# A change to a kernel

A Trainium2 kernel in raw Bass. Each change is traced through the code before it is run; then its result is given, and at the end why.

## The inputs

From the reference program:

~~~python
D_MODEL = 1024
BATCH = 1
SEQ = 1024
DEPTH = 1
DEC_BATCH = 1
DEC_SEQ = 64
PAST_LEN = 512
CHUNK = 64
HEAD_DIM = 64
WINDOW = 128
BAND_CHUNKS = WINDOW // CHUNK
N_HEADS_A = 8
N_KV_A = 2
GROUP_A = N_HEADS_A // N_KV_A
N_HEADS_B = 8
N_BUCKETS = 32
MAX_DISTANCE = 128
Q_BLOCK = 128
D_FF = 2816
PLE_DIM = 256
EPS = 1e-6
NEG = -1e30
A_WIDTH = N_HEADS_A * HEAD_DIM
B_WIDTH = N_HEADS_B * HEAD_DIM
IN_WIDTHS = (A_WIDTH, N_KV_A * HEAD_DIM, N_KV_A * HEAD_DIM, B_WIDTH, B_WIDTH, B_WIDTH, N_HEADS_B)
IN_WIDTH = sum(IN_WIDTHS)
kernel_name = 'chunk_streaming_swa_fox_hybrid_step'
~~~

The reference program's inputs, by name, type and shape:

~~~text
x_prompt: float32 [1, 1024, 1024]
x_sample: float32 [1, 64, 1024]
cache_a_k: float32 [1, 1, 128, 2, 64]
cache_a_v: float32 [1, 1, 128, 2, 64]
cache_b_k: float32 [1, 1, 512, 8, 64]
cache_b_v: float32 [1, 1, 512, 8, 64]
cache_b_logf: float32 [1, 1, 512, 8]
p_prompt: float32 [1, 1, 1024, 256]
p_sample: float32 [1, 1, 64, 256]
ffn1_norm: float32 [1, 1024]
ffn1_w_in: float32 [1, 1024, 5632]
ffn1_w_out: float32 [1, 2816, 1024]
mix_norm: float32 [1, 1024]
w_in: float32 [1, 1024, 2312]
b_forget: float32 [1, 8]
q_norm_a: float32 [1, 64]
k_norm_a: float32 [1, 64]
q_norm_b: float32 [1, 64]
k_norm_b: float32 [1, 64]
sink_a: float32 [1, 8]
rel_bias: float32 [32, 8]
w_branch_a: float32 [1, 512, 1024]
w_branch_b: float32 [1, 512, 1024]
w_branch_gate: float32 [1, 1024, 2048]
w_out: float32 [1, 1024, 1024]
ffn2_norm: float32 [1, 1024]
ffn2_w_in: float32 [1, 1024, 5632]
ffn2_w_out: float32 [1, 2816, 1024]
ple_norm: float32 [1, 1024]
w_ple_gate: float32 [1, 1024, 1024]
w_ple_proj: float32 [1, 256, 1024]
~~~

## The kernel

This version passes the check below. Parts that the changes do not touch are left out, as marked.

~~~python
from contextlib import ExitStack
import itertools
import math
import numpy as np
import concourse.bass as bass
from concourse import mybir
F32 = mybir.dt.float32
F32R = mybir.dt.float32r
ALU = mybir.AluOpType
ACT = mybir.ActivationFunctionType
AX = mybir.AxisListType
P = 128
D_MODEL, D_FF, PLE_DIM = 1024, 2816, 256
SEQ, DEC, PAST, WINDOW = 1024, 64, 512, 128
TOK = SEQ + DEC
# ... lines 16 to 19 left out
KD = D_MODEL // P
CH = [(0, 364), (364, 364), (728, 360)]
# ... lines 22 to 30 left out
W_RING = 3
WARM_UP = 14
FINAL_SPLITS = {0: 1, 12: 2, 18: 3}
STAT_STEPS = {2: (0, 1), 3: (2,)}
U_FFN = FF_GROUPS * 6
E_GROUP = 4 * NCH + 8 * NCH
E_FFN = FF_GROUPS * E_GROUP
U_MIX = 3 + PAIRS + 3 * PAIRS
E_MIX = 2 * NCH
U_MERGE, S_MERGE, E_MERGE = 8 * 4, 6 * 4, 4 * (2 * 4 * NCH + 8 * NCH)
FFN1 = dict(u=0, s=0, e=0)
MIX = dict(u=U_FFN, s=U_FFN, e=E_FFN)
MERGE = dict(u=MIX["u"] + U_MIX, s=MIX["s"] + U_MIX, e=MIX["e"] + E_MIX - 2 * NCH)
FFN2 = dict(u=MERGE["u"] + U_MERGE, s=MERGE["s"] + S_MERGE, e=MERGE["e"] + E_MERGE)
PLE = dict(u=FFN2["u"] + U_FFN, s=FFN2["s"] + U_FFN, e=FFN2["e"] + E_FFN)
N_UNITS = PLE["u"] + 10
H_FFN = FF_GROUPS * 2 * NCH
H_MERGE = KD * NCH
MIX_UNITS = [("ka", 0, 1), ("va", 0, 2), ("qa", 0, 3), ("f", 0, 0), ("qa", 1, 4), ("qa", 2, 5), ("kb", 0, 8),
             ("qa", 3, 6), ("qb", 0, 7), ("vb", 0, 9)]
for _p in range(1, PAIRS):
    MIX_UNITS += [("qb", _p, 7 + 3 * _p), ("kb", _p, 8 + 3 * _p), ("vb", _p, 9 + 3 * _p)]
# ... lines 53 to 58 stand in the diff
        for bs in ((0, 1), (2, 3), (4, 5), (6, 7), (QB,)):
            parts, values = [], []
            for i, b in enumerate(bs):
                at = 256 * i
                if b == QB:
                    keys = [("cache", 0, WINDOW, 0), ("new", SEQ, DEC, WINDOW)]
                    vals = [("cache", 0, P, 0), ("new", QB, DEC, P)]
                elif b == 0:
                    keys, vals = [("new", 0, P, 0)], [("new", 0, P, 0)]
                else:
                    keys = [("new", (b - 1) * P, 2 * P, at)]
                    vals = [("new", b - 1, P, at), ("new", b, P, at + P)]
                parts.append(dict(b=b, at=at, width=sum(k[2] for k in keys), keys=keys, bias0=P if b == 0 else 0,
                                  ocol=0 if b == QB else (b % 4) * P))
                values += [(i, v, n == 0, n == len(vals) - 1) for n, v in enumerate(vals)]
            items.append(dict(branch="a", pair=t, tile=t, rows=DEC if bs[0] == QB else P, parts=parts, values=values,
                              opens=bs[0] in (0, 4, QB), first=True, last=True, diagonal=False,
                              out={3: (0, 512), 7: (512, 512), QB: (SEQ, DEC)}.get(bs[-1])))
    for p in range(PAIRS):
        for b in (7, 6, 5, 4, 3, 2, 1, 0, QB):
            total = KEYS_S if b == QB else (b + 1) * P
            for k0 in range(0, total, 512):
# ... lines 81 to 83 left out
                n_blocks, last = (w + P - 1) // P, k0 + w == total
                values = [(0, ("cache", j, P, j * P) if cache else ("new", QB if b == QB else k0 // P + j, min(w, P), j * P),
                           k0 == j == 0, last and j == n_blocks - 1) for j in range(n_blocks)]
                part = dict(b=b, at=0, width=w, keys=[(src, col, w, 0)], f0=k0, ocol=0 if b == QB else (b % 4) * P)
                items.append(dict(branch="b", pair=p, tile=PAIRS + p, rows=DEC if b == QB else P, parts=[part],
                                  values=values, opens=b in (7, 3, QB) and k0 == 0, first=k0 == 0, last=last,
                                  diagonal=last, total=total,
                                  out={4: (512, 512), 0: (0, 512), QB: (SEQ, DEC)}.get(b) if last else None))
# ... lines 92 to 102 left out
ROUNDS = list(itertools.accumulate(it["last"] for it in ITEMS))
MASKS = list(itertools.accumulate(it["branch"] == "b" and it["diagonal"] for it in ITEMS))
N_EVACS = EVACS[-1]
def take_table():
    done, total = [], 0
    for slot in range(N_SLOTS):
        if slot < DENSE:
            goal = PRODUCTS * (slot + 1)
        elif slot < DENSE + FIRST_B:
            goal = PRODUCTS * DENSE + 6 * NCH * PRODUCTS * (slot - DENSE + 1) // FIRST_B
        else:
            per, n = 3 * NCH * PRODUCTS, min(slot - DENSE - FIRST_B + 1, 3 * ITEMS_B)
            goal = PRODUCTS * DENSE + 6 * NCH * PRODUCTS + per * n // ITEMS_B
            gates = min(max(slot - DENSE - FIRST_B + 1 - 3 * ITEMS_B, 0), ITEMS_B)
            goal += 2 * NCH * PRODUCTS * gates // ITEMS_B
# ... lines 118 to 120 left out
N_CHUNKS = NCH * (len(MIX_UNITS) - 2)
assert TAKEN[-1] == N_CHUNKS * PRODUCTS
def slot_of(product):
    return next(slot for slot in range(N_SLOTS) if TAKEN[slot] > product)
CHUNK_END = [slot_of((x + 1) * PRODUCTS - 1) for x in range(N_CHUNKS)]
CHUNKS_AT = {slot: [x for x in range(N_CHUNKS) if CHUNK_END[x] == slot] for slot in range(N_SLOTS)}
UNIT_START = {n: slot_of(NCH * (n - 2) * PRODUCTS) for n in range(2, len(MIX_UNITS))}
UNIT_END = {n: CHUNK_END[NCH * (n - 2) + NCH - 1] for n in range(2, len(MIX_UNITS))}
def stat_table():
    uses, normed, slot = {}, [], -1
    def use(ready, what):
        nonlocal slot
        slot = max(ready, slot + 1)
# ... lines 134 to 140 left out
    for n, (kind, pair, _) in enumerate(MIX_UNITS):
        if n >= 2 and kind[0] in "qk":
            for c in range(NCH):
                sums(n, c, CHUNK_END[NCH * (n - 2) + c] + 1)
        if kind[0] == "v" and n >= 2 or n == 2:
# ... lines 146 to 150 left out
ST_AT, NORMED, TURNED = stat_table()
# ... lines 152 to 155 left out
def norm_needed(g):
    it = ITEMS[g]
    need = 0
    for part in it["parts"]:
        q_end = min(part["b"] * P + it["rows"], TOK)
        k_end = max([col + width for src, col, width, _ in part["keys"] if src == "new"], default=0)
        for kind, end in (("q" + it["branch"], q_end), ("k" + it["branch"], k_end)):
            n = UNIT_OF[kind, 0 if kind == "ka" else it["pair"]]
# ... lines 164 to 176 left out
Q_SIDE = {n: pair % 2 for n, (kind, pair, _) in enumerate(MIX_UNITS) if kind[0] == "q"}
K_SIDE = {n: 0 if kind == "ka" else 1 - pair % 2 for n, (kind, pair, _) in enumerate(MIX_UNITS) if kind[0] == "k"}
V_SIDE = {n: 1 if kind == "va" else pair % 2 for n, (kind, pair, _) in enumerate(MIX_UNITS) if kind[0] == "v"}
for _n, _side in Q_SIDE.items():
    if _n > 2 and (MIX_UNITS[_n][0], MIX_UNITS[_n][1]) != ("qa", 1):
        _kind, _pair, _ = MIX_UNITS[_n]
# ... lines 183 to 185 left out
class At:
    def __init__(self, base, step=0, i=0):
        self.base, self.step, self.i = base, step, i
    def __add__(self, k):
        return At(self.base + k, self.step, self.i)
    def __sub__(self, k):
        return self + (-k)
    def times(self, k):
        return At(self.base * k, self.step * k, self.i)
    def over(self, k):
        assert self.step % k == 0
        return At(self.base // k, self.step // k, self.i)
    def mod(self, k):
        assert self.step % k == 0
        return self.base % k
    @property
    def v(self):
        return self.base + self.i * self.step if self.step else self.base
def build(nc, x_t, w_units, gains, head_gains, b_forget, sinks, rel_table, constants,
          cache_ak, cache_av, cache_bk, cache_bv, cache_logf, ple_t,
          y_out, ka_out, va_out, kb_out, vb_out, logf_out):
    with ExitStack() as ctx:
        def sem(name):
            return ctx.enter_context(nc.semaphore(name))
# ... lines 210 to 215 left out
        def tensor(name, shape, at=None, dt=F32):
            n = 4 * int(np.prod(shape[1:]))
            if at is None:
                at = place(n)
            return nc.alloc_sbuf_tensor_at(name, list(shape), dt, offset=at), (at + n + 31) // 32 * 32
        x_at = place(4 * KD * TOK)
        x, _ = tensor("x", [P, KD, TOK], x_at)
        h_hi, _ = tensor("h_hi", [P, KD, TOK], dt=F32R)
        h_lo, _ = tensor("h_lo", [P, KD, TOK], dt=F32R)
        w_at = place(4 * W_RING * 1024)
        w_raw, _ = tensor("w_raw", [P, W_RING, 1024], w_at)
        w_lo, _ = tensor("w_lo", [P, W_RING, 1024], w_at, F32R)
        w_hi, _ = tensor("w_hi", [P, W_RING, 1024], dt=F32R)
        hid_at = place(4 * 4 * TOK)
        hid0_hi, hid_next = tensor("hid0_hi", [P, 2, TOK], hid_at, F32R)
        hid0_lo, _ = tensor("hid0_lo", [P, 2, TOK], hid_next, F32R)
        pre_at = place(4 * 2 * TOK)
        pre, pre_next = tensor("pre", [P, TOK], pre_at)
        sig, _ = tensor("sig", [P, TOK], pre_next)
        up_at = place(4 * 4 * CW)
        up, nxt = tensor("up", [P, 2, CW], up_at)
        prod, _ = tensor("prod", [P, 2, CW], nxt)
        o_at = place(4 * 8 * TOK)
        hid1_hi, nxt = tensor("hid1_hi", [P, 2, TOK], o_at, F32R)
        hid1_lo, nxt = tensor("hid1_lo", [P, 2, TOK], nxt, F32R)
        sumsq, nxt = tensor("sumsq", [P, TOK], nxt)
        ple_raw, _ = tensor("ple_raw", [P, 2, TOK], nxt)
        ple_gate, _ = tensor("ple_gate", [P, 4, TOK], o_at)
        onehot, nxt1 = tensor("onehot", [N_BUCKETS, REL], o_at)
        table, nxt1 = tensor("table", [N_BUCKETS, 8], nxt1)
        table_rel, nxt1 = tensor("table_rel", [8, REL], nxt1)
        o_tile = [o_at + 4 * TOK * k for k in range(8)]
        f_cum, nxt = tensor("f_cum", [8, FROW], o_tile[1])
# ... lines 249 to 255 stand in the diff
        square_at = place(4 * 6 * CW)
        square, root_at = tensor("square", [P, 3, CW], square_at)
        root, nxt = tensor("root", [P, TOK], root_at)
        assert nxt <= square_at + 4 * 6 * CW
        head_sq, _ = tensor("head_sq", [P, 2, CW], square_at)
        y, nxt = tensor("y", [P, 2, CW], square_at + 4 * 2 * CW)
        y_sq, _ = tensor("y_sq", [P, 2, CW], square_at + 4 * 4 * CW)
        rstd, _ = tensor("rstd", [P, TOK])
        consts, _ = tensor("consts", [P, 3 * P])
        ones, _ = tensor("ones", [P, P])
        gain, _ = tensor("gain", [P, 4 * KD])
        head_gain, _ = tensor("head_gain", [P, 4])
        eps, _ = tensor("eps", [P, 1])
        b_f, _ = tensor("b_f", [8, 1])
        eps_root, _ = tensor("eps_root", [P, 1])
        f_off, _ = tensor("f_off", [8, 1])
        sink, _ = tensor("sink", [P, PAIRS, 4])
        neg_sink, _ = tensor("neg_sink", [P, PAIRS, 4])
        neg_top, _ = tensor("neg_top", [P, 4, 4])
        row_sum, _ = tensor("row_sum", [P, 4, 4])
        sink_exp, _ = tensor("sink_exp", [P, 4, 4])
        row_inv, _ = tensor("row_inv", [P, 4, 4])
# ... lines 278 to 285 left out
        squares, _ = tensor("squares", [P, 3, TOK], hid_at)
        q0, nxt = tensor("q0", [P, TOK], hid_at)
        k0, nxt = tensor("k0", [P, TOK], nxt)
        k1, nxt = tensor("k1", [P, TOK], nxt)
# ... lines 290 to 296 left out
        v_t, nxt = tensor("v_t", [P, TOK], up_at)
        v_samp0, nxt = tensor("v_samp0", [DEC, P], nxt)
        assert nxt <= up_at + 4 * 4 * CW
        q_side, k_side = (q0, q1), (k0, k1)
# ... lines 301 to 304 left out
        x_saved_dram = nc.dram_tensor("x_saved", [KD, P, TOK], F32, kind="Internal").ap()
        f_dram = nc.dram_tensor("f_cumulative", [8, FROW], F32, kind="Internal").ap()
        rel_dram = nc.dram_tensor("rel_by_position", [8, REL], F32, kind="Internal").ap()
        rows_dram = nc.dram_tensor("rel_rows", [8, P, REL], F32, kind="Internal").ap()
# ... lines 309 to 314 left out
        w_in = [sem(f"w_in{k}") for k in range(W_RING)]
        w_hi_done = sem("w_hi_done")
        w_lo_done = sem("w_lo_done")
# ... lines 318 to 322 left out
        h_hi_done = sem("h_hi_done")
        h_lo_done = sem("h_lo_done")
        stat_full = sem("stat_full")
        root_done = sem("root_done")
        rstd_done = sem("rstd_done")
        sig_done = sem("sig_done")
        gated = sem("gated")
        prod_done = sem("prod_done")
        hid_hi_done = sem("hid_hi_done")
        hid_lo_done = sem("hid_lo_done")
        table_full = sem("table_full")
        table_done = sem("table_done")
        table_out = sem("table_out")
        pr_full = sem("pr_full")
        pr_free = sem("pr_free")
        head_sq_done = sem("head_sq_done")
        head_sum_full = sem("head_sum_full")
        y_ready = sem("y_ready")
        head_sum_read = sem("head_sum_read")
        refined = sem("refined")
        normed = sem("normed")
# ... lines 344 to 349 stand in the diff
        bias_saved = sem("bias_saved")
        bias_in = [sem("bias_in0"), sem("bias_in1")]
        sink_in = sem("sink_in")
        bias_ready = sem("bias_ready")
        acache_in = sem("acache_in")
        bk_in = sem("bk_in")
        bv_in = sem("bv_in")
        fkeys_in = sem("fkeys_in")
        fsamp_in = sem("fsamp_in")
        kv_out = sem("kv_out")
        x_saved = sem("x_saved_done")
        x_back = sem("x_back")
        score_full = sem("score_full")
        score_read = sem("score_read")
        mask_done = sem("mask_done")
        neg_sink_done = sem("neg_sink_done")
        sink_sum = sem("sink_sum")
        exp_done = sem("exp_done")
        den_done = sem("den_done")
        inv_done = sem("inv_done")
        probs_done = sem("probs_done")
# ... lines 371 to 382 left out
        def load_unit(sp, u):
            if u.base >= W_RING:
                sp.wait_ge(w_used, (u - (W_RING - 1)).v)
                plain_wait(sp)
            slot, at = u.mod(W_RING), u.base
            if MIX["u"] <= at < MERGE["u"]:
                at = MIX["u"] + MIX_UNITS[at - MIX["u"]][2]
            src = w_units[bass.ds(u.v, 1), :, :] if u.step else w_units[at:at + 1, :, :]
            sp.dma_start(w_raw[:, slot, :], src.rearrange("a p n -> (a p) n")).then_inc(w_in[slot], 16)
        def landed(u):
            return ((u - u.mod(W_RING)).over(W_RING) + 1).times(16).v
        def split_hi(act, u, s):
            slot = u.mod(W_RING)
            act.wait_ge(w_in[slot], landed(u))
            act.activation(w_hi[:, slot, :], w_raw[:, slot, :], ACT.Copy).then_inc(w_hi_done, 1)
        def split_lo(dve, u, s):
            slot = u.mod(W_RING)
            dve.wait_ge(w_hi_done, (s + 1).v)
            dve.tensor_tensor(w_lo[:, slot, :], w_raw[:, slot, :], w_hi[:, slot, :].bitcast(F32),
                              ALU.subtract).then_inc(w_lo_done, 1)
# ... lines 403 to 420 left out
        def _(pe):
            def three(out, w_cols, u, hi, lo, first, last, then=None):
                slot = u.mod(W_RING)
                for n, (w, m) in enumerate(((w_hi, hi), (w_hi, lo), (w_lo, hi))):
                    mm = pe.matmul(out, w[:, slot, w_cols], m, start=first and n == 0, stop=last and n == 2)
# ... lines 426 to 431 left out
            def unit(u, s, e):
                pe.wait_ge(w_lo_done, (s + 1).v)
                then = w_used
                for c, (c0, n) in enumerate(CH):
                    free_bank(e + c)
                    for k in range(KD):
                        mm = three(psum[:, (e + c).mod(BANKS), 0:n], slice(k * P, (k + 1) * P), u,
                                   h_hi[:, k, c0:c0 + n], h_lo[:, k, c0:c0 + n], k == 0, k == KD - 1, then)
                        then = None
                    mm.then_inc(psum_full, 1)
            def unit_pair(u, s, e, norm):
                for k in range(KD):
# ... lines 444 to 448 left out
                    for j in range(2):
                        if k == 0:
                            pe.wait_ge(w_lo_done, (s + j + 1).v)
# ... lines 452 to 455 left out
                        for c, (c0, n) in enumerate(CH):
# ... lines 457 to 459 left out
                            mm = three(psum[:, ev.mod(BANKS), 0:n], slice(k * P, (k + 1) * P), u + j,
                                       h_hi[:, k, c0:c0 + n], h_lo[:, k, c0:c0 + n], k == 0, k == KD - 1, then)
# ... lines 462 to 466 left out
            def unit_out(u, s, e, rows, h_count=None):
                pe.wait_ge(w_lo_done, (s + 1).v)
                hi, lo = rows
                then = w_used
                for m in range(4):
                    for c, (c0, n) in enumerate(CH):
# ... lines 473 to 476 left out
                        for k in range(2):
                            mm = three(psum[:, ev.mod(BANKS), 0:n], slice(k * 512 + m * P, k * 512 + (m + 1) * P),
                                       u, hi[:, k, c0:c0 + n], lo[:, k, c0:c0 + n], k == 0, k == 1, then)
# ... lines 480 to 510 left out
                    unit(c["u"] + 1, c["s"] + 1, c["e"] + NCH)
                else:
                    unit_pair(c["u"], c["s"], c["e"], norm)
                for n in (2, 3):
                    unit(c["u"] + n, c["s"] + n, c["e"] + n * NCH)
            def group_output(u, s, e, q, par):
                for n in range(2):
                    unit_out(u + n, s + n, e + n * 4 * NCH, hid[par], q if n == 0 else None)
            def ffn(stage, norm, h0):
                u, s, e = At(stage["u"]), At(stage["s"]), At(stage["e"])
                group_hidden(0, dict(u=u, s=s, e=e), norm)
                with pe.Fori(0, (FF_GROUPS - 1) // 2) as i:
                    u, s, e = At(stage["u"] + 4, 12, i), At(stage["s"] + 4, 12, i), At(stage["e"] + 12, 2 * E_GROUP, i)
                    q = At(h0, 12, i)
                    for par in range(2):
                        group_hidden(1, dict(u=u + 6 * par, s=s + 6 * par, e=e + E_GROUP * par))
                        group_output(u + 6 * par + 4, s + 6 * par + 4, e + E_GROUP * par + 12, q + 6 * par, par)
                u, s, e = At(stage["u"] + U_FFN - 2), At(stage["s"] + U_FFN - 2), At(stage["e"] + E_FFN - 24)
                group_output(u, s, e, At(h0 + H_FFN - 6), 0)
            def unit_products(q0, q1):
                for q in range(q0, q1):
                    x, j = divmod(q, PRODUCTS)
# ... lines 533 to 551 stand in the diff
                rows = it["rows"]
                n_q = UNIT_OF["q" + it["branch"], it["pair"]]
                n_k = UNIT_OF["k" + it["branch"], 0 if it["branch"] == "a" else it["pair"]]
                q, k = q_side[Q_SIDE[n_q]], k_side[K_SIDE[n_k]]
                cache = ak_t if it["branch"] == "a" else bk_t
                if need:
                    pe.wait_ge(normed, need)
                if g == 0:
                    pe.wait_ge(psum_free, MIX["e"] + 5)
                else:
                    pe.wait_ge(score_read, 2 * g)
                if any(src == "cache" for part in it["parts"] for src, *_ in part["keys"]):
                    if it["branch"] == "a":
                        pe.wait_ge(acache_in, 32)
                    else:
                        pe.wait_ge(bk_in, 16 * (it["pair"] + 1))
                for i, part in enumerate(it["parts"]):
                    for n, (src, col, width, at) in enumerate(part["keys"]):
                        for h in range(2):
                            hb = HD * h
                            keys = (cache if src == "cache" else k)[hb:hb + HD, col:col + width]
                            mm = pe.matmul(psum[0:rows, SC[h], at:at + width],
# ... lines 574 to 576 left out
            def turns(g):
                it = ITEMS[g]
                rows = it["rows"]
                pe.wait_ge(probs_done, ROUNDS[g] if it["last"] else ROUNDS[g] + 1)
                if g == 0:
                    pe.wait_ge(psum_free, MIX["e"] + 6)
# ... lines 583 to 585 left out
                for h in range(2):
                    for j, (_, (_, _, width, at), _, _) in enumerate(it["values"]):
                        cols = probs[0:rows, h, g % 4, at:at + width]
                        out = psum[0:width, TB[h], j * P:j * P + rows]
                        if width == P:
# ... lines 591 to 594 left out
            def values_product(g, thirds):
# ... lines 596 to 605 left out
                for j, (i, (src, b, width, _), first, last) in enumerate(it["values"]):
                    col = it["parts"][i]["ocol"]
                    for h in range(2):
# ... lines 609 to 613 left out
                        mm = pe.matmul(psum[hb:hb + HD, PV, col:col + rows], vals[0:width, hb:hb + HD],
                                       probs_t[0:width, h, j * P:j * P + rows], start=first, stop=last)
                mm.then_inc(pv_done, 1)
            def sums_bank_free(slot):
                before = max((k for k in ST_AT if k < slot), default=None)
                if before is None:
                    pe.wait_ge(psum_free, MIX["e"] + 3)
# ... lines 621 to 630 left out
            def turned_values(slot, v, group):
                sums_bank_free(slot)
                if v == 1:
                    pe.wait_ge(psum_free, MIX["e"] + 6)
                else:
                    pe.wait_ge(pr_free, NCH * (v - 1))
                if group < 2:
                    for j in range(4):
                        b = 4 * group + j
                        mm = pe.transpose(psum[:, ST, j * P:(j + 1) * P], v_t[:, b * P:(b + 1) * P], ident)
                else:
                    mm = pe.matmul(psum[0:DEC, ST, 0:P], v_t[:, SEQ:TOK], ident, start=True, stop=True)
# ... lines 643 to 671 left out
            u, s, e = At(MIX["u"]), At(MIX["s"]), At(MIX["e"])
# ... lines 673 to 679 left out
            def merge_tile(u, s, e, gates=True):
# ... lines 681 to 683 left out
                then, slot = w_used, (u + 2).mod(W_RING)
                pe.wait_ge(w_in[slot], landed(u + 2))
                for c, (c0, n) in enumerate(CH):
                    for br in range(2):
                        ev = e + 6 + 2 * c + br
                        free_bank(ev)
                        for k in range(4):
                            mm = pe.matmul(psum[:, ev.mod(BANKS), 0:n],
# ... lines 692 to 718 left out
        def _(act):
            def hidden_hi(q, par, tile):
                for c, (c0, n) in enumerate(CH):
                    act.wait_ge(prod_done, (q + c + 1).v)
                    act.activation(hid[par][0][:, tile, c0:c0 + n], prod[:, (q + c).mod(2), 0:n],
                                   ACT.Copy).then_inc(hid_hi_done, 1)
            def scaled_hi(norm, m, c):
                c0, w = CH[c]
                act.activation(h_hi[:, m, c0:c0 + w], x[:, m, c0:c0 + w], ACT.Copy,
# ... lines 728 to 736 left out
            def roots(norm):
                for c, (c0, n) in enumerate(CH):
                    act.wait_ge(stat_full, NCH * norm + c + 1)
                    act.activation(root[:, c0:c0 + n], psum[:, 6 + c % 2, 0:n], ACT.Sqrt, bias=eps[:],
                                   scale=1.0 / D_MODEL).then_inc(root_done, 1)
# ... lines 742 to 782 left out
            def values_by_token(z):
                v, group = TURNED[z]
                before = 0 if v == 1 else UNIT_OF["vb", 0] if v == UNIT_OF["vb", 0] else 1
                if before == 1:
                    act.wait_ge(pv_done, FIRST_B + ITEMS_B * (MIX_UNITS[v][1] - 1))
# ... lines 788 to 794 left out
            def head_square(r):
                n, c = NORMED[r]
                c0, width = CH[c]
                if n == 0:
                    act.wait_ge(psum_free, MIX["e"] + c + 1)
# ... lines 800 to 803 left out
                act.activation(head_sq[:, r % 2, 0:width], normed_tile(r)[:, c0:c0 + width],
                               ACT.Square).then_inc(head_sq_done, 1)
            def head_root(r):
                width = CH[NORMED[r][1]][1]
                part, part_sq = y[:, r % 2, 0:width], y_sq[:, r % 2, 0:width]
# ... lines 809 to 811 left out
                act.activation(part, psum[:, ST, 0:width], ACT.Ln, bias=eps[:], scale=1.0 / HD).then_inc(y_ready, 1)
# ... lines 813 to 816 left out
            def exponents(g):
# ... lines 818 to 820 left out
                for _, part, h, col in head_parts(it):
                    if it["branch"] == "a":
                        cols = probs[0:rows, h, ring, part["at"]:part["at"] + part["width"]]
# ... lines 824 to 834 left out
            def outputs(g):
                it = ITEMS[g]
                if it["out"]:
                    col, width = it["out"]
                    act.wait_ge(pv_done, g + 1)
                    act.activation(o_t[:, it["tile"], col:col + width], psum[:, PV, 0:width], ACT.Copy).then_inc(o_done, 1)
            def log_forget():
                act.wait_ge(f_step, 1)
                act.activation(f_abs[:], f_pre[:], ACT.Abs).then_inc(f_act, 1)
# ... lines 844 to 849 left out
            def mix():
                act.preload_act_table_set("natural_log_exp_and_others")
                for slot in range(N_SLOTS):
# ... lines 853 to 859 left out
                    if slot in ITEM_AT and ITEMS[ITEM_AT[slot]]["last"]:
# ... lines 861 to 865 left out
                    for n in range(3, len(MIX_UNITS)):
                        if UNIT_START[n - 1] == slot:
                            split_hi(act, At(MIX["u"] + n), At(MIX["s"] + n))
# ... lines 869 to 875 left out
            act.dma_start(b_f[:], b_forget).then_inc(consts_in, 16)
            split_hi(act, At(0), At(0))
            act.wait_ge(gain_in, 16)
            for m in range(KD):
                act.wait_ge(x_in[m], 16)
                act.activation(h_hi[:, m, :], x[:, m, :], ACT.Copy, scale=gain[:, m:m + 1]).then_inc(h_hi_done, NCH)
# ... lines 882 to 895 left out
            u, s, e = At(MIX["u"]), At(MIX["s"]), At(MIX["e"])
# ... lines 897 to 899 left out
            def merge_group(g, last):
                u, s, e = At(MERGE["u"] + 8 * g), At(MERGE["s"] + 6 * g), At(MERGE["e"] + 48 * g)
                q, sg = At(H_FFN + 6 * g), At(H_FFN + 12 * g)
                for tile in range(2):
# ... lines 904 to 907 left out
                    for j, buf in enumerate((q0, k1) if early else (pre, sig)):
# ... lines 909 to 916 left out
                if last:
# ... lines 918 to 948 left out
        def _(dve):
            def scaled_lo(norm, m, c):
                c0, w = CH[c]
                dve.scalar_tensor_tensor(h_lo[:, m, c0:c0 + w], x[:, m, c0:c0 + w],
                                         gain[:, norm * KD + m:norm * KD + m + 1],
                                         h_hi[:, m, c0:c0 + w].bitcast(F32), ALU.mult,
# ... lines 955 to 964 left out
            def read_scaled(out, e, c, norm=None):
# ... lines 966 to 970 left out
                dve.tensor_tensor(out, psum[0:rows, e.mod(BANKS), 0:n], rstd[0:rows, c0:c0 + n],
                                  ALU.mult).then_inc(psum_free, 1)
            def hidden_lo(q, par, tile, c):
                c0, n = CH[c]
                dve.wait_ge(hid_hi_done, (q + c + 1).v)
                dve.tensor_tensor(hid[par][1][:, tile, c0:c0 + n], prod[:, (q + c).mod(2), 0:n],
                                  hid[par][0][:, tile, c0:c0 + n].bitcast(F32), ALU.subtract).then_inc(hid_lo_done, 1)
            def group_hidden(u, s, e, q, ga, par, norm=None):
                for tile in range(2):
# ... lines 980 to 987 left out
                    for c, (c0, n) in enumerate(CH):
                        dve.wait_ge(sig_done, (ga["sg"] + 3 * tile + c + 1).v)
# ... lines 990 to 993 left out
                    for c, (c0, n) in enumerate(CH):
                        read_scaled(up[:, c % 2, 0:n], et + 3 + c, c)
                        dve.wait_ge(psum_free, (et + 3 + c + 1).v)
                        dve.wait_ge(gated, (ga["ga"] + 3 * tile + c + 1).v)
                        dve.tensor_tensor(prod[:, (qt + c).mod(2), 0:n], up[:, c % 2, 0:n], pre[:, c0:c0 + n],
# ... lines 999 to 1002 left out
            def add_out(e, m, c, half):
                c0, n = CH[c]
                dve.wait_ge(psum_full, (e + 1).v)
                dve.scalar_tensor_tensor(x[:, m, c0:c0 + n], psum[:, e.mod(BANKS), 0:n], half, x[:, m, c0:c0 + n],
                                         ALU.mult, ALU.add).then_inc(psum_free, 1)
# ... lines 1008 to 1011 left out
                        k = FINAL_SPLITS[n]
                        split_lo(dve, u + k, s + k)
                    add_out(e + n, n // NCH, n % NCH, half)
                    if n >= 3 and n % 2:
                        norm_lo(norm, done)
                        done += 1
                for n in range(done, 24):
                    norm_lo(norm, n)
            def ffn(stage, norm, h0, g0, sg0):
                u, s, e, q = At(stage["u"]), At(stage["s"]), At(stage["e"]), At(h0)
                group_hidden(u, s, e, q, dict(ga=At(g0), sg=At(sg0)), 0, norm)
                with dve.Fori(0, (FF_GROUPS - 1) // 2) as i:
                    for par in range(2):
                        u, s = At(stage["u"] + 4 + 6 * par, 12, i), At(stage["s"] + 4 + 6 * par, 12, i)
                        e = At(stage["e"] + 12 + E_GROUP * par, 2 * E_GROUP, i)
                        group_hidden(u, s, e, At(h0 + 6 + 6 * par, 12, i),
                                     dict(ga=At(g0 + 6 + 6 * par, 12, i), sg=At(sg0 + 6 + 6 * par, 12, i)), 1 - par)
                        for n in range(24):
                            if n % 12 == 0:
                                split_lo(dve, u + 5 + n // 12, s + 5 + n // 12)
                            add_out(e + 12 + n, n // NCH, n % NCH, 0.5)
                u, s, e = At(stage["u"] + U_FFN - 2), At(stage["s"] + U_FFN - 2), At(stage["e"] + E_FFN - 24)
# ... lines 1034 to 1046 stand in the diff
                if c == 0 and kind == "gb":
                    dve.wait_ge(kv_out, 32 * PAIRS)
                if c == 0 and kind == "kb" and pair:
                    dve.wait_ge(kv_out, 32 * pair)
                if x == NCH + NCH - 1 or n == UNIT_OF["qa", 1]:
                    dve.wait_ge(x_saved, 16 * KD)
                dve.wait_ge(pr_full, x + 1)
                dve.tensor_tensor(unit_tile(n)[0:rows, c0:c0 + width], psum[0:rows, x % 2, 0:width],
                                  rstd[0:rows, c0:c0 + width], ALU.mult).then_inc(pr_free, 1)
            def head_norm(r):
                n, c = NORMED[r]
                c0, width = CH[c]
                kind = MIX_UNITS[n][0]
                dst = unit_tile(n)[:, c0:c0 + width]
                part, part_sq = y[:, r % 2, 0:width], y_sq[:, r % 2, 0:width]
                g = {"qa": 0, "ka": 1, "qb": 2, "kb": 3}[kind]
                dve.wait_ge(y_ready, 3 * r + 3)
                dve.scalar_tensor_tensor(part_sq, psum[:, ST, 0:width], HD * EPS, part_sq, ALU.add,
                                         ALU.mult).then_inc(head_sum_read, 1)
                dve.wait_ge(head_sum_read, r + 1)
                dve.scalar_tensor_tensor(part, part_sq, -3.0 * HD, part, ALU.add, ALU.mult).then_inc(refined, 1)
# ... lines 1068 to 1070 left out
            def scores(g):
# ... lines 1072 to 1087 left out
                for i, part, h, col in head_parts(it):
                    width, at = part["width"], part["at"]
                    if i == 0:
                        dve.wait_ge(score_full, 2 * g + h + 1)
                    if it["branch"] == "a":
                        added = bias[0:rows, pair % 2, h, part["bias0"]:part["bias0"] + width]
                        start = neg_sink[0:rows, pair, col:col + 1]
                    else:
                        f = f_samp if part["b"] == QB else f_keys
                        added = f[0:rows, h, part["f0"]:part["f0"] + width]
                        start = -NEG if it["first"] else neg_top[0:rows, ring - 1, col:col + 1]
                    op = dve.tensor_tensor_reduce(probs[0:rows, h, ring, at:at + width], psum[0:rows, SC[h], at:at + width],
                                                  added, 1.0, start, ALU.add, ALU.min, neg_top[0:rows, ring, col:col + 1])
                    if i == len(it["parts"]) - 1:
                        op.then_inc(score_read, 1)
                if it["branch"] == "a":
                    n = 2 * len(it["parts"])
                    dve.wait_ge(score_read, 2 * g + 2)
                    dve.tensor_tensor(sink_exp[0:rows, ring, 0:n], sink[0:rows, pair, 0:n], neg_top[0:rows, ring, 0:n],
                                      ALU.add).then_inc(sink_sum, 1)
            def weights(g):
# ... lines 1109 to 1114 left out
                if a:
                    dve.tensor_tensor(total, total, sink_exp[0:rows, ring, 0:n], ALU.add).then_inc(den_done, 1)
# ... lines 1117 to 1119 left out
                for _, part, h, col in head_parts(it):
                    if a:
                        cols = probs[0:rows, h, ring, part["at"]:part["at"] + part["width"]]
                    else:
                        first = ring if it["first"] else ring - 1
                        cols = probs[0:rows, h, first:ring + 1, :].rearrange("p a n -> p (a n)")[:, 0:it["total"]]
                    op = dve.tensor_scalar(cols, cols, row_inv[0:rows, ring, col:col + 1], None, ALU.mult)
                op.then_inc(probs_done, 1)
            def log_forget():
                dve.wait_ge(f_act, 3)
                dve.wait_ge(f_step, 2)
                dve.scalar_tensor_tensor(f_abs[:], f_pre[:], 0.0, f_abs[:], ALU.min, ALU.subtract).then_inc(f_step, 1)
                dve.wait_ge(f_step, 3)
                dve.wait_ge(cumlog_in, 16)
                dve.tensor_copy(f_cum[:, FROW - DEC:FROW], f_abs[:, SEQ:TOK]).then_inc(f_step, 1)
                dve.wait_ge(f_step, 4)
                dve.tensor_tensor_scan(f_cum[:, 0:SEQ], ones_row[:], f_abs[:, 0:SEQ], 0.0, ALU.mult, ALU.add)
                dve.tensor_tensor_scan(f_cum[:, SEQ:FROW], ones_row[:, 0:KEYS_S], f_cum[:, SEQ:FROW], 0.0,
                                       ALU.mult, ALU.add).then_inc(f_step, 1)
                dve.wait_ge(f_step, 5)
                dve.tensor_copy(f_off[:], f_cum[:, SEQ + PAST - 1:SEQ + PAST]).then_inc(f_step, 1)
# ... lines 1141 to 1146 stand in the diff
                    read_scaled(k0[:, c0:c0 + n], e + c, c, 1)
                for c, (c0, n) in enumerate(CH):
                    read_scaled(v_t[:, c0:c0 + n], e + NCH + c, c)
                dve.memset(ones_row[:], 1.0)
                dve.wait_ge(sink_in, 32)
                dve.tensor_scalar(neg_sink[:], sink[:], -1.0, None, ALU.mult).then_inc(neg_sink_done, 1)
                for slot in range(N_SLOTS):
                    before = ST_AT.get(slot - 1)
                    if before and before[0] == "sums":
                        head_norm(before[1])
                    if slot in ITEM_AT:
                        scores(ITEM_AT[slot])
# ... lines 1159 to 1171 stand in the diff
            dve.memset(eps[:], EPS).then_inc(set_up, 1)
            split_lo(dve, At(0), At(0))
            for m in range(KD):
                dve.wait_ge(h_hi_done, NCH * (m + 1))
                dve.scalar_tensor_tensor(h_lo[:, m, :], x[:, m, :], gain[:, m:m + 1], h_hi[:, m, :].bitcast(F32),
                                         ALU.mult, ALU.subtract).then_inc(h_lo_done, NCH)
                if m == 0:
                    split_lo(dve, At(1), At(1))
                elif m < KD - 1:
                    dve.wait_ge(square_done, m + 1)
                    before = squares[:, 0, :] if m == 1 else sumsq[:]
                    if m > 1:
                        dve.wait_ge(sumsq_done, m)
                    dve.tensor_tensor(sumsq[:], before, squares[:, m % 3, :],
                                      ALU.add).then_inc(sumsq_done, 2 if m == 1 else 1)
            dve.wait_ge(consts_in, 16 * 5)
            for g, scale in enumerate((HD ** -0.5, -1.0, HD ** -0.5, -1.0)):
                op = dve.tensor_scalar(head_gain[:, g:g + 1], head_gain[:, g:g + 1], scale / (2 * HD), None, ALU.mult)
            op.then_inc(set_up, 1)
            ffn(FFN1, 0, 0, 0, 0)
            u, s, e = At(MIX["u"]), At(MIX["s"]), At(MIX["e"])
            split_lo(dve, u + 2, s + 2)
            mix(e)
            def merge_group(g, last):
                u, s, e = At(MERGE["u"] + 8 * g), At(MERGE["s"] + 6 * g), At(MERGE["e"] + 48 * g)
                q, sg = At(H_FFN + 6 * g), At(H_FFN + 12 * g)
                for tile in range(2):
                    ut, st, et, qt = u + 3 * tile, s + 2 * tile, e + 12 * tile, q + 3 * tile
                    early = g == tile == 0
                    gate_a, gate_b = (q0, k1) if early else (pre, sig)
# ... lines 1202 to 1208 left out
                    for c, (c0, n) in enumerate(CH):
                        for br, buf in enumerate((gate_a, gate_b)):
# ... lines 1211 to 1215 left out
                            dve.tensor_tensor(buf[:, c0:c0 + n], psum[:, ev.mod(BANKS), 0:n], buf[:, c0:c0 + n],
                                              ALU.mult).then_inc(psum_free, 1)
                        dve.wait_ge(psum_free, (ev + 1).v)
                        dve.tensor_tensor(prod[:, (qt + c).mod(2), 0:n], gate_a[:, c0:c0 + n], gate_b[:, c0:c0 + n],
                                          ALU.add).then_inc(prod_done, 1)
# ... lines 1221 to 1223 left out
                if last:
# ... lines 1225 to 1237 left out
            for half in range(2):
# ... lines 1239 to 1254 left out
                for m in range(4):
                    for c, (c0, n) in enumerate(CH):
# ... lines 1257 to 1259 left out
                        dve.tensor_tensor(gate, psum[:, e.mod(BANKS), 0:n], gate, ALU.mult).then_inc(psum_free, 1)
                        dve.wait_ge(psum_free, (e + 1).v)
                        dve.tensor_tensor(x[:, 4 * half + m, c0:c0 + n], x[:, 4 * half + m, c0:c0 + n], gate,
                                          ALU.add).then_inc(y_done, 1)
# ... lines 1264 to 1266 left out
        def _(pool):
            def norm_sums(norm):
                for n in range(24):
# ... lines 1270 to 1275 left out
                    else:
                        pool.wait_ge(sumsq_done, sumsq_count(norm) + n - 2)
                        pool.tensor_tensor(sumsq[:, c0:c0 + w], sumsq[:, c0:c0 + w], square[:, n % 3, 0:w],
                                           ALU.add).then_inc(sumsq_done, 1)
# ... lines 1280 to 1288 left out
            for g, it in enumerate(ITEMS):
                if it["branch"] == "b" and it["diagonal"]:
# ... lines 1291 to 1300 left out
                    for h in range(2):
# ... lines 1302 to 1305 left out
                        pool.tensor_tensor(part[:, h, :], part[:, h, :], tri[0:rows, 0:rows], ALU.add).then_inc(mask_done, 1)
# ... lines 1307 to 1309 left out
        def _(sp):
# ... lines 1311 to 1329 left out
            u = At(MIX["u"])
# ... lines 1331 to 1334 left out
            def load_decay(p, tile, col, width, sem_in):
                src = f_dram[2 * p:2 * p + 2, :]
                src = bass.AP(tensor=src.tensor, offset=src.offset + col, ap=[[0, P], [FROW, 2], [1, width]])
# ... lines 1338 to 1348 left out
            sp.wait_ge(psum_full, MIX["e"])
# ... lines 1350 to 1365 left out
            for slot in range(N_SLOTS):
                if slot == 0:
                    sp.wait_ge(psum_free, MIX["e"] + E_MIX)
                    sp.dma_start(va_out, v_t[:]).then_inc(kv_out, 16)
# ... lines 1370 to 1372 left out
                if slot == DENSE + 2:
                    sp.wait_ge(f_step, 4)
                    sp.dma_start(logf_out, f_abs[:]).then_inc(f_out, 16)
                    sp.wait_ge(f_step, 7)
# ... lines 1377 to 1381 left out
                for n in range(2, len(MIX_UNITS)):
                    if UNIT_END[n] == slot:
                        load_unit(sp, u + n + 3)
                    kind, p, _ = MIX_UNITS[n]
                    if kind == "vb" and UNIT_END[n] == slot:
                        sp.wait_ge(pr_free, NCH * (n - 1))
                        sp.dma_start(vb_out[p, :, :], v_t[:]).then_inc(kv_out, 16)
                    if kind == "kb" and SUMS_SLOT[NORM_OF[n, NCH - 1]] + 1 == slot:
# ... lines 1390 to 1424 left out
def buckets():
    rel = np.arange(-(2 * P - 1), P + 1)
    half = N_BUCKETS // 2
    exact = half // 2
    n = np.abs(rel)
    ratio = np.log(np.maximum(n, 1).astype(np.float32) / np.float32(exact)) / np.float32(math.log(MAX_DISTANCE / exact))
    large = np.minimum(exact + (ratio * np.float32(half - exact)).astype(np.int32), half - 1)
    return np.where(rel > 0, half, 0) + np.where(n < exact, n, large)
def shape_constants():
    out = np.zeros((P, 3 * P + REL), np.float32)
    out[:, 0:P] = np.eye(P)
    out[:, P:2 * P] = np.where(np.arange(P)[None, :] > np.arange(P)[:, None], -NEG, 0.0)
    out[:, 2 * P:3 * P] = np.arange(P)[None, :] // HD == np.arange(P)[:, None] // HD
    out[:N_BUCKETS, 3 * P:] = buckets()[None, :] == np.arange(N_BUCKETS)[:, None]
    return out
def columns(w, c0):
    return w[:, c0:c0 + P].reshape(KD, P, P).transpose(1, 0, 2).reshape(P, 1024)
def row_pair(w, r0, half):
    return w[r0:r0 + 2 * P, 512 * half:512 * half + 512].reshape(2, P, 512).transpose(1, 0, 2).reshape(P, 1024)
def ffn_units(w_in, w_out):
    def hidden(g):
        return [columns(w_in, c) for t in (2 * g, 2 * g + 1) for c in (t * P, D_FF + t * P)]
    def output(g):
        return [row_pair(w_out, 2 * P * g, half) for half in range(2)]
    units = hidden(0)
    for g in range(FF_GROUPS - 1):
        units += hidden(g + 1) + output(g)
    return units + output(FF_GROUPS - 1)
def weight_units(a):
    w_in = a["w_in"][0]
# ... lines 1455 to 1461 stand in the diff
        units += [columns(w, p * P) for w in (qb, kb, vb)]
    wa = a["w_branch_a"][0].reshape(8, HD, D_MODEL)[order].reshape(512, D_MODEL)
    both = np.concatenate([wa, a["w_branch_b"][0]])
    wg, wo = a["w_branch_gate"][0], a["w_out"][0]
    for g in range(4):
        for m in (2 * g, 2 * g + 1):
            units += [columns(wg, m * P), columns(wg, D_MODEL + m * P), columns(both, m * P)]
        units += [row_pair(wo, 2 * P * g, half) for half in range(2)]
    units += ffn_units(a["ffn2_w_in"][0], a["ffn2_w_out"][0])
    wp, wq = a["w_ple_gate"][0], a["w_ple_proj"][0]
    for half in range(2):
        units += [columns(wp, m * P) for m in range(4 * half, 4 * half + 4)] + [row_pair(wq, 0, half)]
    return np.stack(units)
def kernel(**inputs):
    import concourse.bacc as bacc
    from concourse.bass_utils import run_bass_kernel_spmd
    a = {k: np.asarray(v) for k, v in inputs.items()}
    order = [h for t in range(4) for h in (t, t + 4)]
    def rows_t(prompt, sample):
        both = np.concatenate([prompt, sample])
        return both.T.reshape(-1, P, TOK)
    arrays = {
        "x_t": rows_t(a["x_prompt"][0], a["x_sample"][0]),
        "w_units": weight_units(a),
        "gains": np.concatenate([a[k][0].reshape(KD, P).T for k in ("ffn1_norm", "mix_norm", "ffn2_norm", "ple_norm")], axis=1),
        "head_gains": np.stack([np.tile(a[k][0], 2) for k in ("q_norm_a", "k_norm_a", "q_norm_b", "k_norm_b")], axis=1),
# ... lines 1488 to 1501 left out
    arrays = {k: np.ascontiguousarray(v) for k, v in arrays.items()}
    aps = {k: nc.dram_tensor(k, v.shape, mybir.dt.from_np(v.dtype), kind="ExternalInput").ap() for k, v in arrays.items()}
    aps.update({k: nc.dram_tensor(k, shape, F32, kind="ExternalOutput").ap() for k, shape in outs.items()})
    build(nc, **aps)
    got = run_bass_kernel_spmd(nc, [arrays], core_ids=[0]).results[0]
    y = got["y_out"].reshape(D_MODEL, TOK).T
# ... lines 1508 to 1514 left out
    return tuple(np.ascontiguousarray(o) for o in out)
~~~

## The check

Each version is built for the chip and then run in the instruction-level simulator with its race detector on. The run must end, and the outputs must be finite and agree with the reference within bounds. A version can fail by a data race, a semaphore race, a deadlock, NaN or inf, wrong values, a read of memory that it has not written, or a refusal by the build. The simulator fills memory that was never written with NaN and refuses most reads of bytes that still belong to an earlier tile.

## Change 1, to the kernel above

~~~diff
--- before.py
+++ after.py
@@ -53,6 +53,7 @@
 MIX_UNITS += [("ga", 0, U_MIX), ("gb", 0, U_MIX + 1)]
 UNIT_OF = {(kind, pair): n for n, (kind, pair, _) in enumerate(MIX_UNITS)}
 PRODUCTS = 3 * KD
+F_LOW = 32
 def attention_items():
     items = []
     for t in range(PAIRS):
@@ -249,7 +250,8 @@
         ones_row, nxt = tensor("ones_row", [8, SEQ], nxt)
         assert nxt <= o_tile[4]
         bias, _ = tensor("bias", [P, 2, 2, 2 * P], o_tile[5])
-        f_pre, _ = tensor("f_pre", [8, TOK], o_tile[6])
+        f_parts, _ = tensor("f_parts", [P, TOK], o_tile[6])
+        f_pre = f_parts[0:8, :]
         f_abs, _ = tensor("f_abs", [8, TOK], o_tile[7])
         v_tok0, _ = tensor("v_tok0", [P, QB, P], o_tile[7])
         o_t, _ = tensor("o_t", [P, 8, TOK], o_at)
@@ -344,6 +346,7 @@
         values_full = sem("values_full")
         values_done = sem("values_done")
         f_step = sem("f_step")
+        f_beside = sem("f_beside")
         f_act = sem("f_act")
         f_out = sem("f_out")
         f_saved = sem("f_saved")
@@ -533,19 +536,25 @@
                     n, c = 2 + x // NCH, x % NCH
                     c0, width = CH[c]
                     k, way = divmod(j, 3)
+                    both = MIX_UNITS[n][0] == "f"
+                    if both and way == 2:
+                        continue
+                    last = j == PRODUCTS - (2 if both else 1)
                     u = At(MIX["u"] + n)
                     slot = u.mod(W_RING)
                     if c == j == 0:
                         pe.wait_ge(w_lo_done, MIX["s"] + n + 1)
+                        if both:
+                            pe.wait_ge(f_beside, 1)
                     if j == 0 and x >= 2:
                         pe.wait_ge(pr_free, x - 1)
                     elif j == 0:
                         pe.wait_ge(psum_free, MIX["e"] + x + 1)
                     mm = pe.matmul(psum[:, x % 2, 0:width], (w_hi, w_hi, w_lo)[way][:, slot, k * P:(k + 1) * P],
-                                   (h_hi, h_lo, h_hi)[way][:, k, c0:c0 + width], start=j == 0, stop=j == PRODUCTS - 1)
+                                   (h_hi, h_lo, h_hi)[way][:, k, c0:c0 + width], start=j == 0, stop=last)
                     if c == j == 0:
                         mm.then_inc(w_used, 1)
-                    if j == PRODUCTS - 1:
+                    if last:
                         mm.then_inc(pr_full, 1)
             def scores(g, need):
                 it = ITEMS[g]
@@ -1034,13 +1043,13 @@
                 final_out(u, s, e, norm + 1, 0.5)
             def unit_tile(n):
                 kind = MIX_UNITS[n][0]
-                return v_t if kind[0] == "v" else {"f": f_pre, "ga": q0, "gb": k1}[kind] if kind[0] in "fg" else \
+                return v_t if kind[0] == "v" else {"f": f_parts, "ga": q0, "gb": k1}[kind] if kind[0] in "fg" else \
                     q_side[Q_SIDE[n]] if n in Q_SIDE else k_side[K_SIDE[n]]
             def read_chunk(x):
                 n, c = 2 + x // NCH, x % NCH
                 kind, pair, _ = MIX_UNITS[n]
                 c0, width = CH[c]
-                rows = 8 if kind == "f" else P
+                rows = F_LOW + 8 if kind == "f" else P
                 if c == 0 and kind == "vb":
                     dve.wait_ge(values_full, 3 * (pair + 1))
                     dve.wait_ge(kv_out, 32 * (pair + 1))
@@ -1141,6 +1150,11 @@
                 dve.wait_ge(f_step, 6)
                 dve.tensor_scalar(f_cum[:, SEQ:FROW], f_cum[:, SEQ:FROW], f_off[:, 0:1], None,
                                   ALU.subtract).then_inc(f_step, 1)
+            def f_low_beside(n):
+                slot = At(MIX["u"] + n).mod(W_RING)
+                hi, lo = (w[:, slot, :].rearrange("p (k n) -> p k n", n=P)[:, :, F_LOW:F_LOW + 8] for w in (w_hi, w_lo))
+                dve.wait_ge(w_lo_done, MIX["s"] + n + 1)
+                dve.tensor_copy(hi, lo).then_inc(f_beside, 1)
             def mix(e):
                 for c, (c0, n) in enumerate(CH):
                     inverse(1, c)
@@ -1159,13 +1173,16 @@
                     for n in range(3, len(MIX_UNITS)):
                         if UNIT_START[n - 1] == slot - 1:
                             split_lo(dve, At(MIX["u"] + n), At(MIX["s"] + n))
+                            if MIX_UNITS[n][0] == "f":
+                                f_low_beside(n)
                     if slot in ITEM_AT and ITEMS[ITEM_AT[slot]]["last"]:
                         weights(ITEM_AT[slot])
                     for x in CHUNKS_AT[slot]:
                         read_chunk(x)
                     if slot == DENSE - 1:
                         dve.wait_ge(pr_free, 2 * NCH)
-                        dve.tensor_scalar(f_pre[:], f_pre[:], b_f[:, 0:1], None, ALU.add).then_inc(f_step, 2)
+                        dve.scalar_tensor_tensor(f_pre[:], f_pre[:], b_f[:, 0:1], f_parts[F_LOW:F_LOW + 8, :], ALU.add,
+                                                 ALU.add).then_inc(f_step, 2)
                     if slot == DENSE + 1:
                         log_forget()
             dve.memset(ones[:], 1.0).then_inc(set_up, 1)
@@ -1455,7 +1472,7 @@
     qa, ka, va, qb, kb, vb, fb = np.split(w_in, np.cumsum([512, 128, 128, 512, 512, 512]), axis=1)
     order = [h for t in range(4) for h in (t, t + 4)]
     qa = qa.reshape(D_MODEL, 8, HD)[:, order].reshape(D_MODEL, 512)
-    fb = np.pad(fb, ((0, 0), (0, P - 8)))
+    fb = np.pad(np.concatenate([fb, np.zeros((D_MODEL, F_LOW - 8), fb.dtype), fb], axis=1), ((0, 0), (0, P - F_LOW - 8)))
     units = ffn_units(a["ffn1_w_in"][0], a["ffn1_w_out"][0])
     units += [columns(fb, 0), columns(ka, 0), columns(va, 0)] + [columns(qa, t * P) for t in range(PAIRS)]
     for p in range(PAIRS):
~~~

### Trace

1. The diff, hunk by hunk.
- Constant `F_LOW = 32`.
- `f_pre` [8, TOK] becomes `f_parts` [P, TOK] at `o_tile[6]`; `f_pre` is now the view `f_parts[0:8, :]`.
- New semaphore `f_beside`.
- PE `unit_products`: the "f" unit skips `way == 2`, ends its group at `j == PRODUCTS - 2`, and waits `f_beside >= 1`. PSUM banks `x % 2`, semaphores `pr_full`, `w_used`.
- DVE `unit_tile`/`read_chunk`: the f chunk is read with 40 rows into `f_parts`.
- DVE `f_low_beside`: copies `w_lo` columns 32:40 of each k-block into `w_hi`, increments `f_beside`.
- DVE `mix`: calls it after `split_lo`; the bias add becomes a `scalar_tensor_tensor` with second input `f_parts[32:40, :]`.
- Host: `fb` is placed in columns 0:8 and again in 32:40.

2. Space. Per partition `f_parts` takes 4 × 1088 = 4352 bytes, the same as the old `f_pre`; only the partition count grows. It fills `o_tile[6]` up to `o_tile[7]`. Does `bias` at `o_tile[5]` reach into it? It holds 2·2·256·4 = 4096 bytes, under 4352, so it ends short of `o_tile[6]`.

3. PE loop by hand. `UNIT_OF["f", 0]` is 3, `NCH` is 3 (three entries in `CH`), so the f chunks have x = 3, 4, 5 and banks 1, 0, 1. `PRODUCTS` = 24.
- j = 0: k = 0, way 0, `start=True`, `w_used` incremented when c = 0.
- j = 2: way 2, skipped; j = 0 is never skipped, so no wait at `j == 0` is lost.
- j = 10: k = 3, way 1, accumulates.
- j = 22: k = 7, way 1, `last` true, `pr_full` incremented. j = 23 is way 2 and skipped.
Each chunk still adds one to `pr_full`, so `dve.wait_ge(pr_full, x + 1)` counts 4, 5, 6 as before. For c = j = 0 and `last` the increments sit on different matmuls. The counts agree.

4. Arithmetic. After the copy, `w_hi` columns 0:8 hold hi(fb) and columns 32:40 hold lo(fb), since `w_lo` columns 32:40 are `w_raw - w_hi` of the duplicated fb. PSUM rows 0:8 receive hi·h_hi + hi·h_lo, rows 32:40 receive lo·h_hi + lo·h_lo. Their sum is the former three products plus the small fourth one. The matmul writes all 128 partitions, so the 40-row read of `psum[0:rows, x % 2, 0:width]` finds written values; rows 8:32 are zero. Both row groups are scaled by `rstd[0:40]`, which other units read over all P rows. The host widths are 8 + 24 + 8 + 88 = 128. The values are sound.

5. The copy into `w_hi`. Can it overtake `split_lo`, which reads `w_hi` and writes `w_lo` on the same engine? `dve.wait_ge(w_lo_done, MIX["s"] + n + 1)` waits for that instruction's own completion increment, which closes it. ACT's `split_hi` write of the slot is behind `w_hi_done`, waited by `split_lo`. PE reads the slot only after `pe.wait_ge(f_beside, 1)`. Can that wait stall for ever? The copy is issued at slot `UNIT_START[2] + 1` directly after the `split_lo` that PE already waits for in the line above, and it has no further wait. `f_beside` has one increment and one wait. Both operands are F32R, start at partition 0, at element-aligned offsets (32 × 4 bytes), and do not overlap. Whether the builder accepts a float32r-to-float32r copy on VectorE, the Trainium skill does not say; this stays open.

6. Reuse of the ring slot. The next `split_hi` on this slot (unit 6) follows `load_unit`, gated on `w_used` of a later unit, whose first matmul follows the f matmuls; MATMULs complete in program order. Those matmuls follow `f_beside`, so the copy is finished. The later DMA into `w_raw` aliases `w_lo`, which the copy reads; the same chain covers it.

7. New bytes: partitions 8:40 of `o_tile[6]`. Who else uses them? `o_t[:, 6, :]` is written by `outputs` for branch b, pair 2 (`tile = PAIRS + p`), long after `DENSE`. Earlier names in the region: `ple_raw` covers tiles 5 and 6 (after 2 + 2 + 1 tiles), used in the PLE stage; the lines that load it are left out. Writes under the name `f_parts` come from `read_chunk` for x = 3, 4, 5, each incrementing `pr_free`, reaching 4, 5, 6. The reader waits `dve.wait_ge(pr_free, 2 * NCH)` = 6, so rows 0:40 and all 1088 columns are written and complete before the first read. No unwritten read arises here.

8. The new bias add.
`dve.scalar_tensor_tensor(f_pre[:], f_pre[:], b_f[:, 0:1], f_parts[F_LOW:F_LOW + 8, :], ALU.add, ALU.add)`
- in0 is `f_parts[0:8, :]`: SBUF, start partition 0, quadrant 0.
- the pointer scalar is `b_f`, [8, 1]: SBUF, start partition 0.
- in1 is `f_parts[32:40, :]`: SBUF, start partition 32, quadrant 1.
Is this operand set allowed? The Trainium skill, page "VectorE: DVE Perf Modes", states that the compiler back end compares the start partitions of the SBUF inputs, pointer scalar included, of `scalar_tensor_tensor` and refuses the instruction with NCC_IBIR297 when they differ. The one exemption is a pointer scalar in PSUM. `b_f` is allocated by `tensor("b_f", [8, 1])`, which calls `alloc_sbuf_tensor_at`, so the exemption does not apply. The start partitions are 0, 0 and 32. The instruction breaks the rule, and the check builds the kernel for the chip before it runs.

9. Is that line emitted? It sits under `if slot == DENSE - 1:` inside `for slot in range(N_SLOTS)`, the place of the old `tensor_scalar` that supplies `f_step` = 2 to `log_forget`. It is traced once in every build.

10. The neighbours of that line, should it get past the build. The same page describes a hang when a later VectorE instruction, not held and with no wait on the first, reads the same quadrant through the second read interface. The next slot's `head_norm` or `scores` carry no printed wait on `f_step`; part of `scores` is left out. This is a possible hazard on the chip and comes only after a build.

11. Other readers of `f_pre`. ACT's `activation(f_abs[:], f_pre[:], ACT.Abs)` waits `f_step >= 1`; the counter jumps 0 → 2 on the single increment, so only that instruction meets the wait. `f_pre[:]` of an access pattern keeps the [8, TOK] shape. DVE's `log_forget` has `f_pre` and `f_abs` both starting at partition 0, and waits `f_step >= 2` first.

12. Weighing. Semaphore counts, PSUM groups, ordering and arithmetic close in steps 3 to 7 and 11. The fault of step 8 does not depend on any schedule and is met at the build, ahead of the possible hang of step 10. The open point of step 5 would, if it failed, also be a refusal. The forecast is that the build refuses the `scalar_tensor_tensor` whose SBUF inputs start at partitions 0 and 32.

Verdict before the run: the build refuses it (chance of passing: 10 in 100).

### Result

The version passed the check.

## Why change 1 passed

A near version read memory that it had not written, or went out of bounds:

~~~text
RuntimeError: Attempt to read data for sbuf tensor f_pre_73 (id: 30) accessed memory that's potentially conflicting with
  - f_parts_72 (line 221, 
~~~

From that version to this one:

~~~diff
--- before.py
+++ after.py
@@ -252,5 +252,5 @@
         bias, _ = tensor("bias", [P, 2, 2, 2 * P], o_tile[5])
         f_parts, _ = tensor("f_parts", [P, TOK], o_tile[6])
-        f_pre, _ = tensor("f_pre", [8, TOK], o_tile[6])
+        f_pre = f_parts[0:8, :]
         f_abs, _ = tensor("f_abs", [8, TOK], o_tile[7])
         v_tok0, _ = tensor("v_tok0", [P, QB, P], o_tile[7])
~~~

The place most open to failure is the name under which the bytes at `o_tile[6]` are written and read. `unit_tile` now returns `f_parts` for the "f" unit, so `read_chunk` for x = 3, 4, 5 writes rows 0:40 (`F_LOW + 8`) under that name. The bias add, behind `dve.wait_ge(pr_free, 2 * NCH)`, then reads `f_pre[:]`. The line `f_pre = f_parts[0:8, :]` makes that a view of the same tensor, so writer and reader share one name.

The near version kept `tensor("f_pre", [8, TOK], o_tile[6])` as a second tensor on the same bytes. No printed line writes under `f_pre` before its first read, and the message reports a read of `f_pre_73` conflicting with `f_parts_72`, likely at the bias add. The rule comes from the message and the check's description: most reads under one tensor of bytes last written under another are refused. In the original kernel `unit_tile` returned `f_pre` itself, so the names matched.

The `scalar_tensor_tensor` has SBUF inputs starting at partitions 0 and 32. The Trainium skill, page "VectorE: DVE Perf Modes", says the compiler back end refuses that with NCC_IBIR297; this build accepted it, so page and result disagree. The hang that page describes for such an instruction on trn2 needs a later VectorE instruction with no held instruction up to and including it. By the page's model the next VectorE instruction is held here, because the SBUF pointer scalar `b_f` starts in quadrant 0 and the input `f_parts[F_LOW:F_LOW + 8, :]` in quadrant 1. The chip was not run, so this rests on that model.

The trace in hindsight. Step 8 went wrong: "The instruction breaks the rule, and the check builds the kernel for the chip before it runs." The start partitions 0, 0 and 32 were read correctly and the page was stated correctly, but the step assumed that this build applies the NCC_IBIR297 comparison. Step 12 then said that the fault "is met at the build", and the verdict left 10 in 100 for a pass. The result shows no refusal. No printed line of the kernel shows which checks the build makes, so the refusal deserved to be held as open rather than certain. Step 10 also went wrong, and step 12 repeated it: it called the hang a possible hazard without applying the page's rule on held instructions. An instruction whose pointer scalar starts in another quadrant than one of its inputs in the same memory holds the next VectorE instruction until it has finished, so by that model no later instruction is exposed.

Step 5's open point, the float32r copy, was accepted too. Step 7 closed the fault of the near version without naming the view line as its guard. The counts of steps 2, 3 and 7 (4352 and 4096 bytes, `pr_full` and `pr_free` at 4, 5, 6) hold on recount.

To carry over. When a change renames the tile that a producer writes, check that every old reader's name is a view of that tensor and not a second allocation on the same bytes. A VectorE `scalar_tensor_tensor` with SBUF inputs in different quadrants was not refused by this build, so weigh it as an open refusal and check by the rule on held instructions whether a later VectorE instruction is exposed to the hang.
